# A change to a kernel

A Trainium2 kernel in raw Bass. Each change is traced through the code before it is run; then its result is given, and at the end why.

## The inputs

From the reference program:

~~~python
D_MODEL = 1024
BATCH = 1
SEQ = 256
DEPTH = 2
CHUNK = 64
D_MIX = D_MODEL
D_POOL = D_MIX // 2
POOL_WINDOWS = (2, 4, 8, 16)
N_POOL_GROUPS = len(POOL_WINDOWS)
POOL_GROUP = D_POOL // N_POOL_GROUPS
D_MLSTM = D_MIX - D_POOL
N_MLSTM_HEADS = 4
MLSTM_HEAD_DIM = D_MLSTM // N_MLSTM_HEADS
CONV_WIDTH = 4
D_IN = D_POOL + 4 * D_MLSTM + 2 * N_MLSTM_HEADS
D_FF_DENSE = ((8 * D_MODEL // 3 + 127) // 128) * 128
N_EXPERTS = 8
TOP_K = 2
D_FF_EXPERT = 7 * D_MODEL // 2
N_DENSE_LAYERS = (DEPTH + 1) // 2
N_MOE_LAYERS = DEPTH // 2
ALPHA = (2 * DEPTH) ** 0.25
BETA = (8 * DEPTH) ** -0.25
LN_EPS = 1e-5
kernel_name = "hybrid_pool_mlstm_moe_deepnorm"
_drawn_inputs = setup_inputs
def setup_inputs(seed: int = 0) -> dict:
    key = jax.random.key(seed)
    ks = jax.random.split(key, 24)
    f32 = jnp.float32
    H = N_MLSTM_HEADS
    nrm = lambda k, shape, scale: jax.random.normal(k, shape, f32) * scale
    x = nrm(ks[0], (BATCH, SEQ, D_MODEL), 1.0)
    w_in = nrm(ks[1], (DEPTH, D_MODEL, D_IN), D_MODEL ** -0.5)
    gate_bias0 = jnp.concatenate([jnp.zeros((H,), f32), jnp.linspace(3.0, 6.0, H, dtype=f32)])
    b_gates = gate_bias0[None, :] + nrm(ks[2], (DEPTH, 2 * H), 0.1)
    conv_w = nrm(ks[3], (DEPTH, CONV_WIDTH, 2 * D_MLSTM), CONV_WIDTH ** -0.5)
    conv_b = nrm(ks[4], (DEPTH, 2 * D_MLSTM), 0.02)
    pool_w = nrm(ks[5], (DEPTH, N_POOL_GROUPS, POOL_GROUP, POOL_GROUP), POOL_GROUP ** -0.5)
    pool_scale = 1.0 + nrm(ks[6], (DEPTH, D_POOL), 0.1)
    mlstm_g = 1.0 + nrm(ks[7], (DEPTH, D_MLSTM), 0.1)
    w_out = nrm(ks[8], (DEPTH, D_MIX, D_MODEL), BETA * D_MIX ** -0.5)
    ln1_g = 1.0 + nrm(ks[9], (DEPTH, D_MODEL), 0.05)
    ln1_b = nrm(ks[10], (DEPTH, D_MODEL), 0.02)
    ln2_g = 1.0 + nrm(ks[11], (DEPTH, D_MODEL), 0.05)
    ln2_b = nrm(ks[12], (DEPTH, D_MODEL), 0.02)
    wg_dense = nrm(ks[13], (N_DENSE_LAYERS, D_MODEL, D_FF_DENSE), D_MODEL ** -0.5)
    wu_dense = nrm(ks[14], (N_DENSE_LAYERS, D_MODEL, D_FF_DENSE), D_MODEL ** -0.5)
    wd_dense = nrm(ks[15], (N_DENSE_LAYERS, D_FF_DENSE, D_MODEL), BETA * D_FF_DENSE ** -0.5)
    w_router = nrm(ks[16], (N_MOE_LAYERS, D_MODEL, N_EXPERTS), D_MODEL ** -0.5)
    b_router = nrm(ks[17], (N_MOE_LAYERS, N_EXPERTS), 0.01)
    wg_exp = nrm(ks[18], (N_MOE_LAYERS, N_EXPERTS, D_MODEL, D_FF_EXPERT), D_MODEL ** -0.5)
    wu_exp = nrm(ks[19], (N_MOE_LAYERS, N_EXPERTS, D_MODEL, D_FF_EXPERT), D_MODEL ** -0.5)
    wd_exp = nrm(ks[20], (N_MOE_LAYERS, N_EXPERTS, D_FF_EXPERT, D_MODEL), BETA * D_FF_EXPERT ** -0.5)
    return {"x": x, "w_in": w_in, "b_gates": b_gates, "conv_w": conv_w, "conv_b": conv_b,
            "pool_w": pool_w, "pool_scale": pool_scale, "mlstm_g": mlstm_g, "w_out": w_out,
            "ln1_g": ln1_g, "ln1_b": ln1_b, "ln2_g": ln2_g, "ln2_b": ln2_b,
            "wg_dense": wg_dense, "wu_dense": wu_dense, "wd_dense": wd_dense,
            "w_router": w_router, "b_router": b_router,
            "wg_exp": wg_exp, "wu_exp": wu_exp, "wd_exp": wd_exp}
def setup_inputs(seed=0):
    import zlib
    import numpy as np
    out = dict(_drawn_inputs(seed))
    spreads = {}
    factors = {'conv_b': 8.0, 'b_router': 18.616}
    for name, (base, spread) in spreads.items():
        noise = np.random.default_rng([zlib.crc32(name.encode()), seed]).standard_normal(out[name].shape)
        drawn = base * np.exp(spread * noise) if base else spread * noise
        out[name] = __import__('jax').numpy.asarray(drawn.astype(out[name].dtype))
    for name, factor in factors.items():
        out[name] = (out[name] * factor).astype(out[name].dtype)
    return out
~~~

## The kernel

This version passes the check below. Parts that the changes do not touch are left out, as marked.

~~~python
from contextlib import ExitStack
import numpy as np
import concourse.bass as bass
from concourse import mybir
F32 = mybir.dt.float32
F32R = mybir.dt.float32r
I32 = mybir.dt.int32
ALU = mybir.AluOpType
ACT = mybir.ActivationFunctionType
AX_X = mybir.AxisListType.X
P = 128
T = 256
TT = T // P
D = 1024
DK = D // P
# ... lines 16 to 29 left out
FBLK = 512
DENSE_BLOCKS = -(-F_DENSE // FBLK)
EBLK = 1024
# ... lines 33 to 38 left out
WIDE, NARROW = 128, 64
ITEM_CAP = [WIDE, NARROW, WIDE, NARROW, WIDE, NARROW, WIDE, NARROW]
# ... lines 41 to 43 left out
PAIRS = E // 2
# ... lines 45 to 67 left out
def pair_order():
    out = []
    for b in range(EXP_BLOCKS):
        before = (b - 1) % EXP_BLOCKS
        for stream, kind, blk in (("A", "g", b), ("B", "g", b), ("A", "u", b), ("B", "u", b), ("A", "d", before),
                                  ("B", "d", before)):
            out += [(stream, kind, blk, q) for q in range(block_units(blk))]
# ... lines 75 to 79 left out
PAIR_FIRST = [None] * LATE + [(s, k, 0, q) for s, k in (("A", "g"), ("A", "u"), ("B", "g"), ("B", "u"))
                              for q in range(block_units(0))] + PAIR[ROUND:]
EXTRA = [("A", kind, b, q) for b in range(EXP_BLOCKS) for kind in "gud" for q in range(block_units(b))]
# ... lines 83 to 88 left out
def dense_unit(kind, b, half=0):
# ... lines 90 to 92 left out
def group_end(order, stream, kind):
    return {v: u[2] for v, u in enumerate(order) if u and u[:2] == (stream, kind) and u[3] == block_units(u[2]) - 1}
class Events:
    def __init__(self, order, first):
        self.gate_a, self.up_a, self.gate_b, self.up_b = (
            group_end(order, s, k) for s, k in (("A", "g"), ("A", "u"), ("B", "g"), ("B", "u")))
# ... lines 99 to 103 left out
        after = {b: v for v, b in down_a.items()}, {b: v for v, b in down_b.items()}
# ... lines 105 to 107 left out
        if first:
            self.read_a[max(self.turn_a, key=lambda v: -self.turn_a[v]) + 2] = 0
LATE_A, LATE_B = ROUND - LATE // 2 - 1, ROUND - 1
SCATTER = {ROUND + 2: (0, 1), ROUND + 3: (2, 3)}
# ... lines 112 to 119 stand in the diff
assert len(SLOT) == PAIR_UNITS and PAIR_UNITS % SPLIT == 0 and PAIR_UNITS % HIGH == 0
C_ID, C_TRI, C_ONES = 0, 128, 256
C_IOTA = C_ONES + T
C_LT = C_IOTA + P
# ... lines 124 to 143 left out
def build(nc, x, w_in, b_gates, conv_w, conv_b, pool_w, pool_scale, mlstm_g, w_out, ln1_g, ln1_b, ln2_g, ln2_b,
          wg_dense, wu_dense, wd_dense, w_router, b_router, wg_exp, wu_exp, wd_exp, consts, out):
    with ExitStack() as ctx:
# ... lines 147 to 157 left out
        XG, EH = DK * P, EBLK
        parts = sb("parts", [P, 3 * (XG + EH) + EBLK + TT * P + P + TT * NARROW], F32R)
# ... lines 160 to 174 left out
        def shaped(v, shape):
            if len(shape) == 1:
                return v
            names = "abcd"[:len(shape)]
            return v.rearrange(f"p ({' '.join(names)}) -> p {' '.join(names)}",
                               **{k: s for k, s in zip(names, shape)})
        def carve(shape, start=None):
# ... lines 182 to 187 left out
            return shaped(v, shape)
        xf = carve([TT, DK, P], 0)
        zqk = carve([8, PAD + T], 0)
        decay = shaped(arena[:, 0:HEADS * (T + P)], [HEADS, T + P])
# ... lines 192 to 198 left out
        conv_acc = shaped(arena[:, at[0] - 2 * (16 + T):at[0] - 2 * 16], [2, T])
# ... lines 200 to 202 left out
        ln_old, ln_new = (shaped(arena[:, n:n + 2 * D], [2, D]) for n in (at[0] - 2 * D, 2048))
# ... lines 204 to 208 left out
        y_hi, y_lo = (shaped(parts[:, n * 2048:(n + 1) * 2048], [8, T]) for n in range(2))
# ... lines 210 to 218 left out
        dh_hi, dh_lo = (shaped(parts[:, n * 2048:(n + 1) * 2048], [2, 4, T]) for n in range(2))
        xt_hi, xt_lo = (x[:].rearrange("p k t -> p (k t)").rearrange("p (t d) -> p t d", t=TT) for x in (x_hi, x_lo))
        xg_hi, xg_lo = (shaped(parts[:, n * XG:(n + 1) * XG], [DK, P]) for n in range(2))
        eh_hi, eh_lo = (shaped(parts[:, 2 * XG + n * EH:2 * XG + (n + 1) * EH], [EH // P, P]) for n in range(2))
# ... lines 223 to 233 stand in the diff
        y_a = carve([D])
        pickc, pickc_n = (shaped(y_a[:, n * TT * P:(n + 1) * TT * P], [TT, P]) for n in range(2))
        scat = carve([2, T])
        gt, eq = (shaped(scat[:, n, 0:TT * E * E], [TT, E, E]) for n in range(2))
# ... lines 238 to 265 left out
        y_x, scat_x, pickc_x = esg, esg_n[:, 0:T], shaped(esg_n[:, T:2 * T], [TT, P])
        order_int = sb("order_int", [P, MAX_ITEMS + 3], I32)
        psum = ctx.enter_context(nc.psum_tensor("bank", [P, 8, HALF], F32))
        bank = [psum[:, n, :] for n in range(8)]
# ... lines 270 to 281 left out
        unit_done, chunk_done, par_turned, turned, gates_mm, cols_mm, bcast_mm, score_mm, pooly_mm, pv_mm, ht_mm, \
            logit_mm, pos_mm, first_mm, gather_a, gather_b, eturn_a, eturn_b, scat_mm, st_mm, fold_mm, tail_mm = map(sem, (
                "unit_done", "chunk_done", "par_turned", "turned", "gates_mm", "cols_mm", "bcast_mm", "score_mm",
                "pooly_mm", "pv_mm", "ht_mm", "logit_mm", "pos_mm", "first_mm", "gather_a", "gather_b", "eturn_a",
                "eturn_b", "scat_mm", "st_mm", "fold_mm", "tail_mm"))
        xf_act, xhi_ready, gate_i, gate_e, gate_l, zqk_ready, qk_ready, u_ready, sig_ready, decay_ready, \
            guard_ready, hstd_ready, yhi_ready, std_ready, dsilu, dhi_ready, esilu, ehi_a, ehi_b, xg_ready, xgn_ready, \
            expo_ready, ysa_ready, ysb_ready, xthi_ready, scat_ready, foldin_ready = map(sem, (
                "xf_act", "xhi_ready", "gate_i", "gate_e", "gate_l", "zqk_ready", "qk_ready", "u_ready",
                "sig_ready", "decay_ready", "guard_ready", "hstd_ready", "yhi_ready", "std_ready", "dsilu",
                "dhi_ready", "esilu", "ehi_a", "ehi_b", "xg_ready", "xgn_ready", "expo_ready", "ysa_ready",
                "ysb_ready", "xthi_ready",
                "scat_ready", "foldin_ready"))
        par_ready, xf_dve, xlo_ready, absf_ready, rows_ready, conv_ready, v_ready, cols_ready, arg_ready, w_ready, \
            ypool_ready, rden_ready, hvar_ready, h_ready, ym_ready, ylo_ready, var_ready, xhat_ready, dh_ready, \
            dlo_ready, logit_ready, chosen_ready, eh_ready, elo_a, elo_b, xgfirst_ready, xtlo_ready, \
            acc_done, out_ready, steps, count_ready, pick_a, pick_b, pickc_ready, cur_ready, tokens_free, order_ready, table_ready = map(sem, (
# ... lines 299 to 301 left out
                "chosen_ready", "eh_ready", "elo_a", "elo_b", "xgfirst_ready", "xtlo_ready", "acc_done",
                "out_ready", "steps", "count_ready", "pick_a", "pick_b", "pickc_ready", "cur_ready", "tokens_free",
# ... lines 304 to 310 left out
        def par_col(name, layer, k):
            if name in R_LN:
                c = R_LN[name] + DK * layer + k
            elif name == "conv_b":
                c = R_CONVB + 8 * layer + k
            elif name == "pool_scale":
                c = R_POOLS + 4 * layer + k
            elif name == "mlstm_g":
# ... lines 319 to 325 left out
        Y_PARTS = [(slice(None), slice(0, 2)), (slice(None), slice(2, 4))] + \
                  [(slice(None), slice(GROUPS, 8), slice(t * P, (t + 1) * P)) for t in range(TT)]
# ... lines 328 to 330 left out
        GATHER_BANKS = (3, 7)
        SUM_A, SUM_B = 0, 4
        FIRST_BANKS = ((4, 6), (5, 7))
        FIRST_B_BANKS = (4, 5)
# ... lines 335 to 392 left out
            return [v for v in range(PAIR_UNITS) if SLOT[v] == s]
        def done(p, v):
            return p * PAIR_UNITS + (MOE_UNIT0 + v - LATE + 1)
        def landing(p, v):
# ... lines 397 to 402 stand in the diff
            s = u % RING
            return fetched[s], j * (16 * len(range(s, ITEM_UNITS, RING))) + 16 * (PAIRS * len(uses(s)) + u // RING + 1)
        def high(v):
            return w_hi[:, (MOE_UNIT0 - LATE + v) % HIGH, :]
# ... lines 407 to 412 left out
        def _(sp):
# ... lines 414 to 444 left out
            def pair_loads(p, order, experts, first=False):
                for v, unit in enumerate(order):
                    if unit is None:
                        continue
                    stream, kind, b, q = unit
# ... lines 450 to 452 left out
                    elif not first:
                        sp.wait_ge(lo_ready, done(p - 1, uses(SLOT[v])[-1]))
                    elif v - LATE < RAW:
                        sp.wait_ge(lo_ready, MOE_UNIT0 + v - LATE - RAW + 1)
                    elif SLOT[v] == 1:
                        sp.wait_ge(ylo_ready, 4 * LAYERS)
                    elif SLOT[v] == 2:
# ... lines 460 to 462 left out
                    fetch(SLOT[v], expert_source(kind, b, q, experts(stream, kind, b, v)), landing(p, v))
            def order_at(k):
                return sp.value_load(order_int[0:1, k], min_val=0, max_val=E - 1)
            def first_expert(stream, kind, b, v):
                if stream == "A":
                    return 0
                if not chosen_b:
                    sp.wait_ge(order_ready, 1)
                    chosen_b.append(order_at(slice(3, 4)))
# ... lines 472 to 474 left out
            def later_loads(p, last=False):
                *late, a, b = (order_at(bass.ds(p * 2 + n, 1) if not last else slice(p * 2 + n, p * 2 + n + 1))
                               for n in range(4))
                pair_loads(p, PAIR, lambda stream, kind, blk, v: late[stream == "B"] if ROUND - LATE <= v < ROUND else
                           a if stream == "A" else b)
            with sp.Fori(1, PAIRS - 1) as p:
                later_loads(p)
            later_loads(PAIRS - 1, last=True)
            for v in range(LATE):
                k, q = divmod(v, LATE // 2)
                if q == 0:
                    e = order_at(slice(E + k, E + k + 1))
                sp.wait_ge(lo_ready, done(PAIRS - 1, uses(SLOT[v])[-1]))
                fetch(SLOT[v], expert_source("d", EXP_BLOCKS - 1, q, e), landing(PAIRS, v))
# ... lines 489 to 499 left out
            for n in range(2):
                c = slice(n * HALF, (n + 1) * HALF)
# ... lines 502 to 505 left out
        def _(pool):
# ... lines 507 to 510 left out
            g.memset(shift[:, P // 2:].bitcast(F32), 0.0).then_inc(shift_zero, 1)
            g.memset(fold[0:NARROW, :].bitcast(F32), 0.0).then_inc(fold_zero, 1)
# ... lines 513 to 575 left out
            def token_rows(s, tiles=range(TT)):
# ... lines 577 to 579 left out
                elif s == 4:
# ... lines 581 to 603 left out
        def _(act):
# ... lines 605 to 607 left out
            def shift_rows():
                act.wait_ge(ident_in, 16)
                a.copy(shift[:, 0:NARROW], ident[:, P - NARROW:]).then_inc(shift_ready, 1)
            def round_unit(s, to, landed_at, free):
                act.wait_ge(*landed_at)
                act.wait_ge(unit_done, free)
                a.copy(to, ring[s]).then_inc(hi_ready, 1)
# ... lines 615 to 618 left out
            def round_hi(n):
# ... lines 620 to 625 left out
                a.copy(w_hi[:, n % HIGH, :], raw[:, n % RAW, :]).then_inc(hi_ready, 1)
# ... lines 627 to 632 left out
            def turn(s):
                if s:
                    norm_std(s, 0)
                for t in range(TT):
# ... lines 637 to 639 left out
                    for k in range(DK // 2):
                        src = bank[TURN_BANKS[t][0]][:, k * P:(k + 1) * P]
                        if s == 0:
                            a.copy(xf[:, t, k, :], src).then_inc(xf_act, 1)
# ... lines 644 to 654 left out
            def x_high(s, t, n):
                act.wait_ge(*xf_event(s, t, n))
                a.copy(x_hi[:, 4 * n:4 * n + 4, t * P:(t + 1) * P], xf[:, t, 4 * n:4 * n + 4, :]) \
                    .then_inc(xhi_ready, 1)
            def mixer(l):
# ... lines 660 to 669 left out
                def copies(kind, c0):
                    for c in range(4):
                        act.wait_ge(*chunk_event(l, kind, c))
                        a.copy(zqk[:, c0 + c, PAD:], bank[c][:, 0:T]).then_inc(zqk_ready, 1)
# ... lines 674 to 707 left out
                for c in range(GROUPS):
                    act.wait_ge(*chunk_event(l, "p", c))
                    a.copy(ubuf[:, c, 16:], bank[c][:, 0:T]).then_inc(u_ready, 1)
                ahead()
                ahead()
                def y_round(at_y):
                    a.copy(y_hi[at_y], yT[at_y]).then_inc(yhi_ready, 1)
# ... lines 715 to 732 left out
            def dense():
# ... lines 734 to 738 left out
                def hidden_hi(c):
# ... lines 740 to 742 left out
                    a.copy(dh_hi[:, c // 4 % 2, c % 4, :], dh[:, c % 2, :]).then_inc(dhi_ready, 1)
# ... lines 744 to 764 left out
            def token_high(t):
                act.wait_ge(tokens_ready, TT * 2 + t + 1)
                a.copy(xt_hi[:, t, :], tokens[:, t, :]).then_inc(xthi_ready, 1)
            token_high(0)
            ahead()
            token_high(1)
            act.wait_ge(logit_ready, 1)
            for t in range(TT):
# ... lines 773 to 785 stand in the diff
                a.activation(to[0:rows, 0:w], wide_bank(n, w, rows), ACT.Silu).then_inc(esilu, 1)
            def hidden_high(i, b):
                for half in range(EXP_WIDTH[b] // HALF):
                    act.wait_ge(eturn_a, i * FILLS + (2 * b + half + 1))
                    a.copy(eh_hi[:, 4 * half:4 * half + 4, :].rearrange("p j c -> p (j c)"), bank[WORK_A + half]) \
                        .then_inc(ehi_a, 1)
            def hidden_high_b(i, b):
                n = EXP_WIDTH[b] // P
                act.wait_ge(eturn_b, i * EXP_BLOCKS + (b + 1))
                a.copy(eh_n[:, 0:n, 0:NARROW],
                       bank[WORK_B][:, 0:n * NARROW].rearrange("p (j c) -> p j c", c=NARROW)).then_inc(ehi_b, 1)
            def lower_rows(b, c0):
                w = EXP_WIDTH[b]
                a.copy(fold[NARROW:, c0:c0 + w],
                       psum[NARROW:, WORK_B:WORK_B + 2, :].rearrange("p a b -> p (a b)")[:, 0:w]) \
                    .then_inc(foldin_ready, 1)
            def pair(p, first=False, last=False):
                at = IN_FIRST if first else IN_PAIR
                for v in range(LATE if first else 0, PAIR_UNITS):
# ... lines 805 to 824 left out
                    if v in at.fold_g:
# ... lines 826 to 829 left out
                        gate_silu(b, esg_n, WORK_B, NARROW)
                    if v in at.read_a:
                        act.wait_ge(unit_done, done(p, v))
                        hidden_high(p, at.read_a[v])
                    if v in at.read_b:
# ... lines 835 to 841 stand in the diff
                        act.wait_ge(unit_done, done(p, v))
                        a.copy(y_b, wide_bank(SUM_B, D)).then_inc(ysb_ready, 1)
                    if v == STEP_SLOTS:
                        act.wait_ge(st_mm, p + 1)
# ... lines 846 to 859 stand in the diff
                    round_extra(u)
                for u, (_, kind, b, q) in enumerate(EXTRA):
                    if u + HI_AHEAD < ITEM_UNITS:
                        round_extra(u + HI_AHEAD)
# ... lines 864 to 866 left out
                    if kind == "g":
                        act.wait_ge(eturn_a, i * FILLS + (turned_fills(b - 1) if b else 0))
                        if b == 0:
                            act.wait_ge(scat_mm, 4 * j + 4 * (PAIRS - 1))
# ... lines 871 to 874 left out
                a.copy(y_x, wide_bank(SUM_A, D)).then_inc(ysa_ready, 1)
                act.wait_ge(st_mm, i + 1)
                a.copy(scat_x, bank[3][:, 0:T]).then_inc(scat_ready, 1)
            for n in range(2):
                act.wait_ge(first_mm, n + 1)
                a.copy(four(xg_hi, n), bank[FIRST_BANKS[n][0]]).then_inc(xg_ready, 1)
            pair(0, first=True)
            with act.Fori(1, PAIRS - 1) as p:
                pair(p)
            pair(PAIRS - 1, last=True)
            for v in range(HI_AHEAD, LATE):
                round_expert(PAIRS, v)
            act.wait_ge(unit_done, done(PAIRS, LATE // 2 - 1))
            a.copy(y_a, wide_bank(SUM_A, D)).then_inc(ysa_ready, 1)
            act.wait_ge(unit_done, done(PAIRS, LATE - 1))
            a.copy(y_b, wide_bank(SUM_B, D)).then_inc(ysb_ready, 1)
# ... lines 891 to 899 left out
        def _(dve):
# ... lines 901 to 923 left out
            def turn(s):
# ... lines 925 to 936 left out
                if s < 3:
                    for n in range(2):
                        for t in range(TT):
                            dve.wait_ge(xhi_ready, 2 * TT * s + TT * n + t + 1)
                            at_x = (slice(None), slice(4 * n, 4 * n + 4), slice(t * P, (t + 1) * P))
# ... lines 942 to 1090 left out
            def residual_half(s, t, n):
                c = slice(n * HALF, (n + 1) * HALF)
# ... lines 1093 to 1178 left out
            def wide_picks(slot_of):
                for t in range(TT):
                    v.tensor_scalar(pick[:, t, :], iota, slot_of(t), None, ALU.is_equal).then_inc(pick_a, 1)
# ... lines 1182 to 1185 left out
            def narrow_picks(slot_of):
                for t in range(TT):
                    v.tensor_scalar(pick_n[:, t, :], iota[:, 0:NARROW], slot_of(t), None, ALU.is_equal) \
                        .then_inc(pick_b, 1)
# ... lines 1190 to 1290 left out
            def hidden_low_b(i, b):
                n = EXP_WIDTH[b] // P
                dve.wait_ge(ehi_b, i * EXP_BLOCKS + (b + 1))
                v.tensor_tensor(eh_n[:, 0:n, NARROW:],
                                bank[WORK_B][:, 0:n * NARROW].rearrange("p (j c) -> p j c", c=NARROW),
                                eh_n[:, 0:n, 0:NARROW].bitcast(F32), ALU.subtract).then_inc(elo_b, 1)
# ... lines 1297 to 1345 left out
            for n in range(2):
# ... lines 1347 to 1349 left out
                v.tensor_copy(xg_lo[:, 4 * n:4 * n + 4, :].rearrange("p k c -> p (k c)"), bank[FIRST_BANKS[n][1]]) \
                    .then_inc(xgfirst_ready, 1)
# ... lines 1352 to 1362 left out
            for t in range(TT):
                for n in range(2):
                    q = 2 * t + n
                    add_scattered(tail_mm, q + 1, q, bank[TAIL_BANKS[q]])
                    dve.wait_ge(acc_done, 4 * n_over + (4 * (PAIRS - 1) + q + 1))
# ... lines 1368 to 1376 left out
        def _(pe):
            mm = nc.tensor.matmul
# ... lines 1379 to 1385 left out
            def logits(t, ks):
                for k in ks:
                    pe.wait_ge(*xf_event(3, t, k // 4))
                    last = mm(bank[0][:, t * E:(t + 1) * E], xf[:, t, k, :], rout_w[:, k, :],
# ... lines 1390 to 1403 left out
            def x_parts(k, c=slice(None)):
                return x_hi[:, k, c], x_lo[:, k, c]
            def first_product(psum, hi, lo, s):
                pe.wait_ge(xhi_ready, 2 * TT * s + TT)
                for k in range(4):
                    mm(psum, hi[:, k, :], x_hi[:, k, :], start=k == 0, stop=False)
                    mm(psum, lo[:, k, :], x_hi[:, k, :], start=False, stop=False)
                pe.wait_ge(xlo_ready, 2 * TT * s + TT)
                for k in range(4):
                    mm(psum, hi[:, k, :], x_lo[:, k, :], start=False, stop=False)
            def mixer(l):
                def chunks(kind, half, free=None):
                    arrived(mixer_unit(l, kind, half))
                    hi, lo = parts_of(mixer_unit(l, kind, half), FBLK)
                    for c in range(4):
                        if half == 0 and free is not None:
                            pe.wait_ge(*free(c))
                        if kind == "q" and half == 0 and c == 0:
                            first_product(bank[c][:, 0:T], hi[:, :, 0:P], lo[:, :, 0:P], 2 * l)
                            continue
                        for kk in range(4):
                            w = (slice(None), kk, slice(c * P, (c + 1) * P))
                            last = product(bank[c][:, 0:T], (hi[w], lo[w]), x_parts(4 * half + kk),
                                           half == 0 and kk == 0, half == 1 and kk == 3)
                        if c == 3:
                            last.then_inc(unit_done, 1)
                        elif half == 1:
                            last.then_inc(chunk_done, 1)
                def gates():
# ... lines 1433 to 1436 left out
                    for t in range(TT):
                        for k in range(DK):
                            last = mm(bank[6][0:32 + HEADS, t * P:(t + 1) * P], gate_w[:, l, k, :], xf[:, t, k, :],
# ... lines 1440 to 1456 left out
                for half in range(2):
# ... lines 1458 to 1460 left out
                    for t in range(TT):
                        for kk in range(4):
                            last = product(bank[4 + t][:, :], x_parts(4 * half + kk, slice(t * P, (t + 1) * P)),
                                           (w[0][:, kk, :], w[1][:, kk, :]), half == 0 and kk == 0,
                                           half == 1 and kk == 3)
                        if t == TT - 1:
                            last.then_inc(unit_done, 1)
                        elif half == 1:
# ... lines 1469 to 1475 left out
                for h in range(HEADS):
                    if h == 2:
                        pe.wait_ge(v_ready, TT * l + 1)
                    last = mm(bank[(7, 4)[h // 2]][:, (h % 2) * T:(h % 2 + 1) * T],
# ... lines 1480 to 1488 left out
                for h, n in enumerate(SCORE_BANKS):
                    mm(bank[n][:, 0:T], qkT[:, HEADS + h, 0:P], qkT[:, h, :], start=True, stop=True)
                    mm(bank[n][:, T:T + P], qkT[:, HEADS + h, P:T], qkT[:, h, P:T], start=True, stop=True) \
# ... lines 1492 to 1496 left out
                for t in range(TT):
                    for h in range(HEADS):
                        for w, s in wts[t][h]:
                            mm(bank[4][:, t * HEADS + h:t * HEADS + h + 1], w, ones[:, 0:1],
                               start=s == 0, stop=s == t)
                for t in range(TT):
                    for h in range(HEADS):
                        for w, s in wts[t][h]:
                            last = mm(bank[PV_BANKS[t]][:, h * DH:(h + 1) * DH], w, v_sb[:, s, h * DH:(h + 1) * DH],
# ... lines 1506 to 1508 left out
                def pool_maps(n):
                    for g in range(2):
                        pe.wait_ge(pool_ready, GROUPS * l + 2 * n + g + 1)
                        last = mm(bank[POOL_BANKS[n]][:, g * T:(g + 1) * T], pool_ws[:, 2 * n + g, :],
# ... lines 1513 to 1518 left out
                def project(units, t):
                    for half in range(2):
                        for q in units:
                            w = parts_of(mixer_unit(l, "w", q), D)
                            for kk in range(2):
                                y = (slice(None), 2 * q + kk, slice(t * P, (t + 1) * P))
                                r = (slice(None), kk, slice(half * HALF, (half + 1) * HALF))
                                last = product(bank[SUM_BANKS[t][half]][:, :], (y_hi[y], y_lo[y]),
                                               (w[0][r], w[1][r]), q == 0 and kk == 0, q == 3 and kk == 1)
                            if (t, half) == (TT - 1, 1):
                                last.then_inc(unit_done, 1)
                            elif q == 3:
# ... lines 1531 to 1550 left out
            def dense():
                def gate_up(b):
                    n = dense_chunks(b)
                    whole = b == DENSE_BLOCKS - 1
                    for kind in "gu":
                        cols_ = slice(0, T) if kind == "g" else slice(T, 2 * T)
                        for half in range(1 if whole else 2):
                            unit = dense_unit(kind, b, half)
                            arrived(unit)
                            hi, lo = parts_of(unit, n * P)
                            if unit == dense_unit("g", 0, 1):
                                pe.wait_ge(xlo_ready, 2 * TT * 2)
                            ks = range(DK) if whole else range(4 * half, 4 * half + 4)
                            for j in range(n):
# ... lines 1565 to 1567 left out
                                if unit == DENSE_UNIT0 and j == 0:
                                    first_product(bank[2][:, cols_], hi[:, :, 0:P], lo[:, :, 0:P], 1)
                                    continue
                                for kk, k in enumerate(ks):
                                    w = (slice(None), kk, slice(j * P, (j + 1) * P))
                                    last = product(bank[(2, 3, 6, 7)[c % 4]][:, cols_], (hi[w], lo[w]), x_parts(k),
# ... lines 1574 to 1576 left out
                                elif kind == "u" and (whole or half == 1):
                                    last.then_inc(chunk_done, 1)
                def down(pieces):
# ... lines 1580 to 1582 left out
                    for t in range(TT):
                        for n in range(2):
                            for b, half in pieces:
                                w = parts_of(dense_unit("d", b, half), D)
                                for jj in range(2):
                                    j = 2 * half + jj
                                    y = (slice(None), b % 2, j, slice(t * P, (t + 1) * P))
                                    r = (slice(None), jj, slice(n * HALF, (n + 1) * HALF))
# ... lines 1591 to 1595 left out
                                elif b == DENSE_BLOCKS - 1:
# ... lines 1597 to 1618 left out
            mm(bank[0][:, 2 * E:3 * E], tri, chosen[:, 0, :], start=True, stop=True)
            mm(bank[0][:, 3 * E:4 * E], ones, chosen[:, 0, :], start=True, stop=False)
            mm(bank[0][:, 3 * E:4 * E], tri, chosen[:, 1, :], start=False, stop=True)
            mm(bank[0][:, 4 * E:5 * E], ones, chosen[:, 0, :], start=True, stop=False)
            mm(bank[0][:, 4 * E:5 * E], ones, chosen[:, 1, :], start=False, stop=True).then_inc(pos_mm, 1)
            def gather_half(parts_, picks, n, psum, width, c0):
                for k in range(4 * n, 4 * n + 4):
                    at_c = (k % 4) * P + c0
                    for t in range(TT):
# ... lines 1628 to 1642 stand in the diff
            def scatter_pair(q, psum, scattered):
                t, n = divmod(q, 2)
                at_t, at_d = slice(t * P, (t + 1) * P), slice(n * HALF, (n + 1) * HALF)
                mm(psum, scat[:, 0, at_t], y_a[:, at_d], start=True, stop=False)
                mm(psum, scat[:, 1, at_t], y_b[:, at_d], start=False, stop=True).then_inc(scattered, 1)
            def one_pass(psum, left, right, first, last):
                mm(psum, left, right[0], start=first, stop=False)
                return mm(psum, left, right[1], start=False, stop=last)
            def unit(v, split, stream, kind, b, q):
                times = product if stream == "A" else one_pass
                pe.wait_ge(lo_ready, split)
                if kind == "d":
                    w = halves(v, D)
                    sums = SUM_A if stream == "A" else SUM_B
                    for hw in range(2):
                        for jj in range(2):
                            j = 2 * q + jj
                            left = (eh_hi[:, j, :], eh_lo[:, j, :]) if stream == "A" else eh_n[:, j, :]
                            r = (slice(None), jj, slice(hw * HALF, (hw + 1) * HALF))
                            last = times(bank[sums + hw], left, (w[0][r], w[1][r]), b == 0 and q == 0 and jj == 0,
                                         b == EXP_BLOCKS - 1 and q == 1 and jj == 1)
                else:
# ... lines 1665 to 1667 left out
                    for kk in range(kn):
                        k = kn * q + kk
                        left = (xg_hi[:, k, :], xg_lo[:, k, :]) if stream == "A" else xg_n[:, k, :]
                        for hf in range(width // HALF):
                            r = (slice(None), kk, slice(hf * HALF, (hf + 1) * HALF))
                            last = times(bank[(WORK_A if stream == "A" else WORK_B) + hf], left, (w[0][r], w[1][r]),
# ... lines 1674 to 1680 left out
            def turn_b(i, b):
                pe.wait_ge(eh_ready, 2 * EXP_BLOCKS * i + (2 * b + 2))
                pe.sem_inc(turn_go, 1)
                for j in range(EXP_WIDTH[b] // P):
                    last = tr(bank[WORK_B][:, j * NARROW:(j + 1) * NARROW], esg_n[0:NARROW, j * P:(j + 1) * P],
                              ident[0:NARROW, 0:NARROW])
                last.then_inc(eturn_b, 1)
            def add_lower(b, c0):
                for hf in range(EXP_WIDTH[b] // HALF):
                    last = mm(bank[WORK_B + hf], shift, fold[:, c0 + hf * HALF:c0 + (hf + 1) * HALF],
                              start=False, stop=True, skip_group_check=True)
                last.then_inc(fold_mm, 1)
            def pair(p, first=False, last=False):
# ... lines 1694 to 1710 stand in the diff
                        pe.wait_ge(esilu, 2 * EXP_BLOCKS * p + (2 * b + 1))
                    elif (stream, kind) == ("B", "u"):
                        pe.wait_ge(esilu, 2 * EXP_BLOCKS * p + (2 * b + 2))
                    elif stream == "A" and not late:
# ... lines 1715 to 1717 left out
                        elif b == 0:
                            pe.wait_ge(acc_done, 4 * p - 2)
                    elif not late:
# ... lines 1721 to 1723 left out
                    elif stream == "B":
                        pe.wait_ge(elo_b, EXP_BLOCKS * p)
                for u, what in enumerate(PAIR_FIRST if first else PAIR):
                    if what is None:
                        continue
# ... lines 1729 to 1734 stand in the diff
                        add_lower(at.fold_g[u], 0)
                    if u in at.fold_u:
                        b = at.fold_u[u]
                        pe.wait_ge(foldin_ready, 2 * EXP_BLOCKS * p + (2 * b + 2))
                        add_lower(b, HALF if EXP_WIDTH[b] == HALF else 0)
                    if u in at.turn_a:
                        pe.wait_ge(eh_ready, 2 * EXP_BLOCKS * p + (2 * at.turn_a[u] + 1))
                        turn_a(p, at.turn_a[u])
# ... lines 1743 to 1749 stand in the diff
                            pe.wait_ge(ysa_ready, p)
                            pe.wait_ge(ysb_ready, p)
                        for q in SCATTER[u]:
                            scatter_pair(q, bank[(SUM_A, SUM_B)[q // 2] + q % 2], scat_mm)
                    if u == STEP_SLOTS:
                        pe.wait_ge(pickc_ready, 2 * TT * p + 2 * TT)
                        for n, picks in enumerate((pickc, pickc_n)):
                            for t in range(TT):
# ... lines 1758 to 1775 stand in the diff
                    elif q == 0 and kind == "u":
                        pe.wait_ge(esilu, j * EXP_BLOCKS + (E * EXP_BLOCKS + b + 1))
                    elif q == 0:
# ... lines 1779 to 1783 left out
                    unit(u, done_extra(j, u), "A", kind, b, q)
                pe.wait_ge(pickc_ready, TT * j + (2 * TT * PAIRS + TT))
# ... lines 1786 to 1790 left out
                pe.wait_ge(ysb_ready, PAIRS)
                for q in range(4):
                    t, n = divmod(q, 2)
                    if q >= 2:
                        pe.wait_ge(acc_done, 4 * j + (4 * (PAIRS - 1) + q - 1))
                    mm(bank[SUM_B + q % 2], scat_x[:, t * P:(t + 1) * P], y_x[:, n * HALF:(n + 1) * HALF],
                       start=True, stop=True).then_inc(scat_mm, 1)
                pe.wait_ge(acc_done, 4 * j + 4 * PAIRS)
# ... lines 1799 to 1801 left out
            pe.wait_ge(pick_a, 2)
            pe.wait_ge(xthi_ready, TT)
            for n in range(2):
                gather_half(xt_hi, pick, n, bank[FIRST_BANKS[n][0]], P, 0).then_inc(first_mm, 1)
            pe.wait_ge(xtlo_ready, TT)
            for n in range(2):
                gather_half(xt_lo, pick, n, bank[FIRST_BANKS[n][1]], P, 0).then_inc(first_mm, 1)
            pair(0, first=True)
            with pe.Fori(1, PAIRS - 1) as p:
                pair(p)
            pair(PAIRS - 1, last=True)
            pe.wait_ge(elo_a, FILLS * PAIRS)
            for v in range(LATE):
                k, q = divmod(v, LATE // 2)
                if v == LATE // 2:
                    pe.wait_ge(elo_b, EXP_BLOCKS * PAIRS)
                unit(v, done(PAIRS, v), "AB"[k], "d", EXP_BLOCKS - 1, q)
# ... lines 1819 to 1824 left out
            pe.wait_ge(ysa_ready, PAIRS)
            pe.wait_ge(ysb_ready, PAIRS)
# ... lines 1827 to 1862 left out
~~~

## The check

Each version is built for the chip and then run in the instruction-level simulator with its race detector on. The run must end, and the outputs must be finite and agree with the reference within bounds. A version can fail by a data race, a semaphore race, a deadlock, NaN or inf, wrong values, a read of memory that it has not written, or a refusal by the build. The simulator fills memory that was never written with NaN and refuses most reads of bytes that still belong to an earlier tile.

## Change 1, to the kernel above

~~~diff
--- before.py
+++ after.py
@@ -112,8 +112,8 @@
 ADD = {ROUND + 4: 0, ROUND + 5: 1, ROUND + 6: 2, ROUND + 7: 3}
 STEP_CUR, STEP_SLOTS_A, STEP_SLOTS_B, STEP_PICK_A, STEP_PICK_B = 46, 47, 48, 54, 57
 STEP_SLOTS = 68
-GATHER_A = {74: 0, 77: 1}
-GATHER_B, GATHER_B_FIRST = 79, 9
+GATHER = {76: 0, 78: 1, 80: 2, 82: 3}
+GATHER_B_FIRST = 9
 IN_PAIR, IN_FIRST = Events(PAIR, False), Events(PAIR_FIRST, True)
 RING = 9
 SLOT = [s for n in (9, 9, 9, 9, 8, 8, 8, 8, 8, 8) for s in range(n)]
@@ -223,11 +223,12 @@
         at_fold = 2 * (XG + EH)
         fold = parts[:, at_fold:at_fold + EBLK]
         at_pick = at_fold + EBLK
-        pick = shaped(parts[:, at_pick:at_pick + TT * P], [TT, P])
-        shift = parts[:, at_pick + TT * P:at_pick + TT * P + P]
-        at_n = at_pick + TT * P + P
-        pick_n = shaped(parts[:, at_n:at_n + TT * NARROW], [TT, NARROW])
-        at_n += TT * NARROW
+        BOTH = P + NARROW
+        pick_both = shaped(parts[:, at_pick:at_pick + TT * BOTH], [TT, BOTH])
+        pick, pick_n = pick_both[:, :, 0:P], pick_both[:, :, P:]
+        at_n = at_pick + TT * BOTH
+        shift = parts[:, at_n:at_n + P]
+        at_n += P
         xg_n, eh_n = (shaped(parts[:, at_n + n * XG:at_n + (n + 1) * XG], [DK, P]) for n in range(2))
         esg = carve([EBLK], 2048)
         esg_n = carve([EBLK])
@@ -397,6 +398,10 @@
             s = SLOT[v]
             here = uses(s).index(v) + 1 - (1 if s < LATE else 0)
             return fetched[s], p * (16 * len(uses(s))) + 16 * here
+        def gathered(p, q):
+            return p * 4 + (q - 3), p * 4 + (q - 1)
+        def gathered_extra(j, n):
+            return j * 2 + (4 * (PAIRS - 1) + n + 1), j * 2 + (4 * (PAIRS - 1) + n + 3)
         def done_extra(j, u):
             return j * ITEM_UNITS + (MOE_UNIT0 + PAIRS * PAIR_UNITS + u + 1)
         def landing_extra(j, u):
@@ -773,13 +778,21 @@
                 a.activation(expo[:, t, :], logit[:, t, :], ACT.Exp, bias=top[:, t:t + 1]).then_inc(expo_ready, 1)
             def four(x, n):
                 return x[:, 4 * n:4 * n + 4, :].rearrange("p k c -> p (k c)")
-            def take_a(i, n):
-                act.wait_ge(gather_a, 2 * i + (n - 1))
+            def take_both(p, q):
+                act.wait_ge(gather_a, gathered(p, q)[0])
+                ks = slice(2 * q, 2 * q + 2)
+                hi, lo = (bank[n][:, 0:2 * BOTH].rearrange("p (k c) -> p k c", c=BOTH) for n in GATHER_BANKS)
+                a.copy(xg_hi[:, ks, :], hi[:, :, 0:P])
+                a.copy(xg_lo[:, ks, :], lo[:, :, 0:P])
+                a.copy(xg_n[:, ks, 0:NARROW], hi[:, :, P:])
+                a.copy(xg_n[:, ks, NARROW:], lo[:, :, P:]).then_inc(xg_ready, 1)
+            def take_extra(j, n):
+                act.wait_ge(gather_a, gathered_extra(j, n)[0])
                 a.copy(four(xg_lo, n), bank[GATHER_BANKS[1]])
                 a.copy(four(xg_hi, n), bank[GATHER_BANKS[0]]).then_inc(xg_ready, 1)
-            def take_b(i, banks):
+            def take_b(banks):
                 for n in range(2):
-                    act.wait_ge(gather_b, 2 * i + (n + 1))
+                    act.wait_ge(gather_b, n + 1)
                     a.copy(four(xg_n, n), bank[banks[n]]).then_inc(xgn_ready, 1)
             def gate_silu(b, to, n, rows):
                 w = EXP_WIDTH[b]
@@ -835,7 +848,7 @@
                         act.wait_ge(unit_done, done(p, v))
                         hidden_high_b(p, at.read_b[v])
                     if v == GATHER_B_FIRST and first:
-                        take_b(0, FIRST_B_BANKS)
+                        take_b(FIRST_B_BANKS)
                     if v == LATE_A and not first:
                         a.copy(y_a, wide_bank(SUM_A, D)).then_inc(ysa_ready, 1)
                     if v == LATE_B and not first:
@@ -846,14 +859,12 @@
                         if not first:
                             act.wait_ge(scat_mm, 4 * p)
                         a.copy(scat.rearrange("p a t -> p (a t)"), bank[3]).then_inc(scat_ready, 1)
-                    if v in GATHER_A and not last:
-                        take_a(p + 1, GATHER_A[v])
-                    if v == GATHER_B and not last:
-                        take_b(p + 1, GATHER_BANKS)
+                    if v in GATHER and not last:
+                        take_both(p + 1, GATHER[v])
             def extra(j):
                 i = j + PAIRS
                 for n in range(2):
-                    take_a(i, n)
+                    take_extra(j, n)
                 def round_extra(u):
                     round_unit(u % RING, high(u), landing_extra(j, u), done_extra(j, u - HIGH if u >= HIGH else -1))
                 for u in range(HI_AHEAD):
@@ -1628,15 +1639,28 @@
                         last = mm(psum[:, at_c:at_c + width], parts_[:, t, k * P:(k + 1) * P], picks[:, t, :],
                                   start=t == 0, stop=t == TT - 1)
                 return last
-            def gather_wide(i, n):
+            def gather_pair(p, q):
+                if q == 0:
+                    pe.wait_ge(pick_a, 2 * p + 2)
+                    pe.wait_ge(pick_b, 2 * p + 2)
+                else:
+                    pe.wait_ge(xg_ready, gathered(p, q - 1)[1])
+                for n, parts_ in zip(GATHER_BANKS, (xt_hi, xt_lo)):
+                    for kk in range(2):
+                        k = 2 * q + kk
+                        for t in range(TT):
+                            last = mm(bank[n][:, kk * BOTH:(kk + 1) * BOTH], parts_[:, t, k * P:(k + 1) * P],
+                                      pick_both[:, t, :], start=t == 0, stop=t == TT - 1)
+                last.then_inc(gather_a, 1)
+            def gather_extra(j, n):
                 if n == 0:
-                    pe.wait_ge(pick_a, 2 * i + 2)
+                    pe.wait_ge(pick_a, 2 * j + (2 * PAIRS + 2))
                 else:
-                    pe.wait_ge(xg_ready, 2 * i + 1)
+                    pe.wait_ge(xg_ready, gathered_extra(j, 0)[1])
                 gather_half(xt_hi, pick, n, bank[GATHER_BANKS[0]], P, 0)
                 gather_half(xt_lo, pick, n, bank[GATHER_BANKS[1]], P, 0).then_inc(gather_a, 1)
-            def gather_narrow(i, banks):
-                pe.wait_ge(pick_b, 2 * i + 2)
+            def gather_narrow(banks):
+                pe.wait_ge(pick_b, 2)
                 for n in range(2):
                     gather_half(xt_hi, pick_n, n, bank[banks[n]], NARROW, 0)
                     gather_half(xt_lo, pick_n, n, bank[banks[n]], NARROW, NARROW).then_inc(gather_b, 1)
@@ -1694,17 +1718,14 @@
                 at = IN_FIRST if first else IN_PAIR
                 def start_block(stream, kind, b, late):
                     if (stream, kind) == ("A", "g"):
-                        if b == 0:
-                            pe.wait_ge(xg_ready, 2 * p + 2)
-                            if first:
-                                pe.wait_ge(xgfirst_ready, 2)
-                            else:
-                                pe.wait_ge(xgn_ready, 2 * p + 2)
+                        if b == 0 and first:
+                            pe.wait_ge(xg_ready, 2)
+                            pe.wait_ge(xgfirst_ready, 2)
                         if b or not first:
                             pe.wait_ge(elo_a, p * FILLS + (turned_fills(b - 1) if b else 0))
                     elif (stream, kind) == ("B", "g"):
-                        if b == 0:
-                            pe.wait_ge(xgn_ready, 2 * p + 2)
+                        if b == 0 and first:
+                            pe.wait_ge(xgn_ready, 2)
                         if b or not first:
                             pe.wait_ge(elo_b, EXP_BLOCKS * p + b)
                     elif (stream, kind) == ("A", "u"):
@@ -1729,6 +1750,8 @@
                     stream, kind, b, q = what
                     if q == 0:
                         start_block(stream, kind, b, ROUND - LATE <= u < ROUND)
+                    if (stream, kind, b) == ("A", "g", 0) and not first:
+                        pe.wait_ge(xg_ready, gathered(p, q)[1])
                     unit(u, done(p, u), stream, kind, b, q)
                     if u in at.fold_g:
                         pe.wait_ge(foldin_ready, 2 * EXP_BLOCKS * p + (2 * at.fold_g[u] + 1))
@@ -1743,7 +1766,7 @@
                     if u in at.turn_b:
                         turn_b(p, at.turn_b[u])
                     if u == GATHER_B_FIRST and first:
-                        gather_narrow(0, FIRST_B_BANKS)
+                        gather_narrow(FIRST_B_BANKS)
                     if u in SCATTER and not first:
                         if 0 in SCATTER[u]:
                             pe.wait_ge(scat_ready, p)
@@ -1758,18 +1781,15 @@
                                 c = (n * TT + t) * P
                                 turned_slots = tr(bank[3][:, c:c + P], picks[:, t, :], ident)
                         turned_slots.then_inc(st_mm, 1)
-                    if u in GATHER_A and not last:
-                        if GATHER_A[u] == 0:
+                    if u in GATHER and not last:
+                        if GATHER[u] == 0:
                             pe.wait_ge(scat_ready, p + 1)
-                        gather_wide(p + 1, GATHER_A[u])
-                    if u == GATHER_B and not last:
-                        pe.wait_ge(xg_ready, 2 * p + 4)
-                        gather_narrow(p + 1, GATHER_BANKS)
+                        gather_pair(p + 1, GATHER[u])
             def extra(j):
                 i = j + PAIRS
                 for n in range(2):
-                    gather_wide(i, n)
-                pe.wait_ge(xg_ready, 2 * i + 2)
+                    gather_extra(j, n)
+                pe.wait_ge(xg_ready, gathered_extra(j, 1)[1])
                 for u, (_, kind, b, q) in enumerate(EXTRA):
                     if q == 0 and kind == "g":
                         pe.wait_ge(elo_a, i * FILLS + (turned_fills(b - 1) if b else 0))
~~~

### Trace

1. Diff, in order:
 - `GATHER_A`/`GATHER_B` (units 74, 77, 79) become `GATHER = {76: 0, 78: 1, 80: 2, 82: 3}`.
 - `pick` and `pick_n` become views of `pick_both` [2, 192]; `shift` moves behind it.
 - `gathered` and `gathered_extra` give thresholds on `gather_a` and `xg_ready`.
 - ACT: `take_both` reads banks 3 and 7 and writes `xg_hi`, `xg_lo`, `xg_n`; `take_extra`; `take_b` serves only the first pair.
 - PE: `gather_pair` writes banks 3 and 7; `gather_extra`; `gather_narrow` serves only the first pair.
 - PE `start_block`: the `xg_ready` and `xgn_ready` waits remain only for `first`; a per-unit wait on `xg_ready` is added for A gate block 0.
 - Call sites in both `pair` functions and in `extra`.

2. Space. Before: 256 + 128 + 128 columns for pick, shift and pick_n. After: 2 * 192 + 128 = 512. Equal, and `at_n` ends at the same column for `xg_n`. Within the allocation.

3. Picks. `pick[:, t, :]` is columns 0:128 of a 192-wide row, `pick_n[:, t, :]` the last 64. `wide_picks` and `narrow_picks` write them under those names, and together they cover all 192 columns that `gather_pair` reads. The waits `pick_a >= 2p+2` and `pick_b >= 2p+2` stand before q = 0. Initialised and ordered.

4. PSUM extent. `(kk+1) * BOTH` reaches 384 fp32 of 512, inside one 2 KiB bank. Does the start of the kk=1 group spoil kk=0? The Trainium skill's PSUM page says a first matmul clears has_written bits, not data; kk=0 has finished both t before kk=1 starts. Data stays.

5. Counts. `gather_a` starts at 0 and `xg_ready` at 2 after the first copies. p=1, q=0: `gathered` = (1, 3), the first new increment of each. q=3: (4, 6). p=2, q=0: (5, 7). p=3, q=3: (12, 14). `gathered_extra(0, 0)` = (13, 15), (0, 1) = (14, 16), (1, 0) = (15, 17). These match one increment per step. `gather_b` gets 2 and is awaited at 1 and 2. No semaphore is short.

6. Unit numbering. `PAIR_UNITS` is len(SLOT) = 36 + 48 = 84. F = 3584 gives block widths 1024, 1024, 1024, 512, so 4, 4, 4, 2 units per kind; 14 * 6 = 84 agrees. Block 3 in a pair: A gate 68-69, B gate 70-71, A up 72-73, B up 74-75, A down of block 2 76-79, B down 80-83. Units 0-3 of a pair are A gate block 0, 4-7 B gate.

7. Does `take_both` overwrite xg while PE still reads it? The last readers are units 73 (`xg_hi`, `xg_lo`) and 75 (`xg_n`). Gather 0 comes after unit 76, and its `gather_a` precedes the copy. Matmuls complete in program order by the TensorE page, so this closes.

8. Does A gate see its data? Unit q reads k = 2q and 2q+1 for width 1024, exactly the slices `ks = 2q:2q+2`, and waits `gathered(p, q)[1]`. B gate follows unit 3, which waited for q = 3, so `xg_n` is whole. Closed.

9. Banks at entry to the gathers. Bank 3 held turned slots from `STEP_SLOTS`; `scat_ready >= p+1` is still awaited at q = 0. `SUM_A` covers 0-1 and `SUM_B` 4-5; the two-bank work areas are therefore 2-3 and 6-7, and block 3, 512 wide, uses only 2 and 6. Banks 3 and 7 are free in 76-82.

10. Between gathers: q waits for `xg_ready` of q-1, so takes 0, 1 and 2 have read banks 3 and 7 before gather 3. Gather 3 is issued after unit 82 and ACT's take 3 follows `gather_a`. Ordered internally.

11. What holds the next use of bank 3? PE program from there, pair 0 to 1: gather 3 (`gather_a` = 4), unit 83 (banks 4-5), then unit 0 of p=1. Unit 0 runs `for hf in range(width // HALF)` over `bank[WORK_A + hf]`, so hf=1 writes bank 3, with width 1024. Its waits: `elo_a >= FILLS`, `xg_ready >= gathered(1, 0)[1]` = 3, and `lo_ready >= done(1, 0)`. `xg_ready` is already at least 5 when gather 3 ran, so the wait for 3 holds nothing. Take 3, which reads `bank[3]` for `xg_hi` and `xg_n`, is reported only by 6, awaited at unit 3.

12. The old block waited `xg_ready >= 2p+2` and `xgn_ready >= 2p+2` before unit 0. A gate does not read `xg_n`, so the second protected the banks. It now stands nowhere for p > 0.

13. Could `elo_a` cover take 3? It needs ACT's `hidden_high` of block 3. That writes `eh_hi`, which A down of block 2 reads until unit 79. The read table lines are left out, but a placement at unit 79 is what the buffer asks for, ahead of the take at 82. ACT work earlier than take 3 cannot prove it finished. `elo_b`, whose ACT copy may come only after unit 83, is first awaited at unit 4.

14. Could `lo_ready` cover it? It follows `hi_ready` for unit 0, rounded `HI_AHEAD` units early. The epilogue `range(HI_AHEAD, LATE)` shows the loop wraps by `HI_AHEAD`, so rounding falls at v = 84 - `HI_AHEAD`: 81 for three, 82 for two, 83 for one. The constant and the loop body are left out; only the value one, or rounding placed behind the take, would order it.

15. Bank 7 and the middle and last trips. B gate at unit 4 follows unit 3's wait for q = 3, so bank 7 is safe. Pair 2 repeats step 11: `gathered(2, 0)[1]` = 7 against take 3 at 10. Pair 3 repeats it. `extra` waits `gathered_extra(j, 1)[1]` before its first unit, so it is whole there.

16. Weighing. Space, counts, picks and data arrival close. What stays open is PE writing bank 3 in unit 0 while ACT may still read the last gather from it. The PSUM page calls such a same-bank meeting a collision. The values may also go wrong, but the race is met first, at the start of pair 1. The forecast is a data race on bank 3, with the left-out ahead distance the main doubt.

Verdict before the run: it fails with a data race (chance of passing: 19 in 100).

### Result

The version failed with a data race.

~~~text
PsumBankConflict: PSUM bank conflict (core 0): PE WRITE(bank) and the earlier Activation READ(bank) both use PSUM bank 3, partitions 0-31, and nothing orders them: the earlier instruction is Activation instruction #365 and engine PE is only synchronized with Activation instructions through #361.
Prior Instruction I-2964 : ACT TensorCopy out=[dt.float32r@parts_set+6400:[[7680, 128], [128, 2], [1, 64]]] in=[dt.float32@bank_set+1664:[[4096, 128], [192, 2], [1, 64]]] 
Current Instruction I-10690 :  PE Matmult out=[dt.float32@bank_set+1536:[[4096, 128], [1, 512]]] in=[dt.float32r@w_hi_set+2560:[[8192, 128], [1, 512]], dt.float32r@parts_set:[[7680, 128], [1, 128]]] start_tensor_calc=True stop_tensor_calc=False tile_size=(128, 128) tile_position=(0, 0) 
  Fil
~~~

## Trying a fix

Step 11 found this. PE's write at bank_set+1536 is bank 3, hf=1; Activation #365 reads 1664, `hi[:, :, P:]`, and writes parts 6400 = 5632 + 6 * 128, take 3's `xg_n`. PE is synchronized through #361 only. Unit 0 needs take 3's count; the text ends cut at "Fil".

~~~diff
--- before.py
+++ after.py
@@ -1751,6 +1751,6 @@
                     if q == 0:
                         start_block(stream, kind, b, ROUND - LATE <= u < ROUND)
-                    if (stream, kind, b) == ("A", "g", 0) and not first:
-                        pe.wait_ge(xg_ready, gathered(p, q)[1])
+                    if (stream, kind, b, q) == ("A", "g", 0, 0) and not first:
+                        pe.wait_ge(xg_ready, gathered(p, 3)[1])
                     unit(u, done(p, u), stream, kind, b, q)
                     if u in at.fold_g:
~~~

Unit 0 of pairs 1, 2 and 3 now waits for `xg_ready` 6, 10 and 14, the increment on take 3's last copy, so banks 3 and 7 are read and every slice is written before it. Take 3 depends on gather 3, already issued after unit 82, so no cycle shows. The combined gathers stay. The remaining risk is a left-out DVE wait on the old `gather_b` or `xgn_ready` counts, which the early stop could have hidden. Chance of passing: 85 in 100.

The patched version passed the check.

The run confirms that a full wait at unit 0 clears the race and that no hidden DVE count fails; the patched version was not run on a chip. The patch cures the fault. It gives up the start of A gate units 0 to 2 on their own slices, though the `hf` = 0 matmul ahead of the first bank 3 write needed only slice 0. The combined gathers stay. Unit 0 itself writes bank 3, so units 1 and 2 could not safely have started before take 3 had read that bank.

## Why change 1 failed

The rule is that two engines must not meet in one PSUM bank and quadrant; it is in the message and in the Trainium skill's PSUM page. The wait of the change tracks the slice of `xg_hi` and `xg_lo` that a unit reads, not the bank that it writes. Before the change, `pe.wait_ge(xgn_ready, 2 * p + 2)` held unit 0 until the last gather copy had finished. The page records collisions and wrong reads, so a chip would be exposed when timings overlap (not run).

The trace in hindsight. The forecast was right, and by the real cause. Step 11 decided it, and step 12 correctly named the removed `xgn_ready` wait; both hold. Steps 13 and 14 rested on left-out lines, the `read_a` table and `HI_AHEAD`. The result settles both: neither `elo_a` nor `lo_ready` ordered the last take before unit 0. Step 9's work banks, inferred there, are borne out for bank 3 by the message. The patched version passed with the wait for take 3 moved up to unit 0, which agrees with steps 5, 11 and 15: the counts and bank 7 needed no mending.

To carry over. When one wait for the whole hand-over is split into waits per slice of data, check each PSUM bank that the early units write against the last reader of that bank, since a wait sized for the operand may leave the output bank unguarded.
